# A change to a kernel

A Trainium2 kernel in raw Bass. Each change is traced through the code before it is run; then its result is given, and at the end why.

## The inputs

From the reference program:

~~~python
D_MODEL = 1024
BATCH = 1
SEQ = 512
DEPTH = 2
HEAD_DIM = 64
N_HEADS_A = 8
N_HEADS_B = 8
WIDTH_A = N_HEADS_A * HEAD_DIM
WIDTH_B = N_HEADS_B * HEAD_DIM
DILATED_CONFIGS = ((128, 1), (512, 4), (2048, 16))
SEG = 128
Q_BLOCK = 128
RET_HEADS = 4
RET_QK_DIM = D_MODEL // RET_HEADS
RET_V_DIM = 2 * D_MODEL // RET_HEADS
RET_CHUNK = 128
MLP_HIDDEN = 4 * D_MODEL
RMS_EPS = 1e-6
GN_EPS = 1e-6
EVEN_IN = 3 * WIDTH_A + 3 * WIDTH_B + N_HEADS_B
ODD_IN = 6 * D_MODEL
N_EVEN = (DEPTH + 1) // 2
N_ODD = DEPTH // 2
kernel_name = "hybrid_dilated_fox_retention_trunk"
_drawn_inputs = setup_inputs
def setup_inputs(seed: int = 0) -> dict:
    key = jax.random.key(seed)
    ks = jax.random.split(key, 12)
    f32 = jnp.float32
    out_scale = (2.0 * DEPTH) ** -0.5
    def dense(k, shape, fan_in, scale=1.0):
        return jax.random.normal(k, shape, f32) * (scale * fan_in ** -0.5)
    return {
        "x": jax.random.normal(ks[0], (BATCH, SEQ, D_MODEL), f32),
        "norm_mix_g": 1.0 + 0.02 * jax.random.normal(ks[1], (DEPTH, D_MODEL), f32),
        "norm_ffn_g": 1.0 + 0.02 * jax.random.normal(ks[2], (DEPTH, D_MODEL), f32),
        "even_w_in": dense(ks[3], (N_EVEN, D_MODEL, EVEN_IN), D_MODEL),
        "even_b_f": 2.0 + 0.5 * jax.random.normal(ks[4], (N_EVEN, N_HEADS_B), f32),
        "even_w_out": dense(ks[5], (N_EVEN, WIDTH_A + WIDTH_B, D_MODEL), WIDTH_A + WIDTH_B, out_scale),
        "odd_w_in": dense(ks[6], (N_ODD, D_MODEL, ODD_IN), D_MODEL),
        "odd_w_out": dense(ks[7], (N_ODD, 2 * D_MODEL, D_MODEL), 2 * D_MODEL, out_scale),
        "ffn_w_in": dense(ks[8], (DEPTH, D_MODEL, MLP_HIDDEN), D_MODEL),
        "ffn_w_out": dense(ks[9], (DEPTH, MLP_HIDDEN, D_MODEL), MLP_HIDDEN, out_scale),
        "final_g": 1.0 + 0.02 * jax.random.normal(ks[10], (D_MODEL,), f32),
    }
def setup_inputs(seed=0):
    import zlib
    import numpy as np
    out = dict(_drawn_inputs(seed))
    spreads = {}
    factors = {'norm_mix_g': 3.677, 'norm_ffn_g': 3.289, 'final_g': 2.927}
    for name, (base, spread) in spreads.items():
        noise = np.random.default_rng([zlib.crc32(name.encode()), seed]).standard_normal(out[name].shape)
        drawn = base * np.exp(spread * noise) if base else spread * noise
        out[name] = jnp.asarray(drawn.astype(out[name].dtype))
    for name, factor in factors.items():
        out[name] = (out[name] * factor).astype(out[name].dtype)
    return out
~~~

## The kernel

This version passes the check below. Parts that the changes do not touch are left out, as marked.

~~~python
from contextlib import ExitStack
import numpy as np
import concourse.bass as bass
from concourse import mybir
F32 = mybir.dt.float32
# ... lines 6 to 11 stand in the diff
S = 512
D = 1024
TT = S // P
KT = D // P
HD = 64
WA = 512
NHEAD = 16
NFOX = 8
RH = 4
HID = 4096
CHUNKS = HID // D
EPS = 1e-6
PASSES = ((0, 0), (0, 1), (1, 0))
NEG = -1e30
BIG = 3.0e38
PAN_O = 8
JOB_O = 4 * PAN_O + 1
DEV_O = 9
A11, A12, S1, S4, S2, S3, A22 = ("A11", "A12", "S1", "S4", "S2", "S3", "A22")
# ... lines 31 to 33 left out
VALUES = (tuple(b for _, b in FIRST), tuple(b for _, b in SECOND))
# ... lines 35 to 50 left out
QK_VALUES = tuple(value for _, value, _ in QK_ORDER)
# ... lines 52 to 147 left out
    return e_first_job(panel) + 2 * (pair % 2) + (1 - which if panel == LAST_PANEL else which)
def e_lev(job):
    return e_aev(job) - (4 if job < e_first_job(4) else 8)
def e_aev(job):
    return job + 1 if job < GATE_JOB else job
STEPS = {7: [(0, None, None, None)],
         8: [(1, 0, None, None)],
         9: [(2, 1, 0, None)],
         10: [(3, 2, 1, None)],
         11: [(4, 3, 2, 0)],
         12: [(5, 4, 3, None)],
         13: [(6, 5, 4, 1)],
         14: [(7, 6, 5, None)],
         15: [(8, 7, 6, 2)],
         16: [(9, 8, 7, None)],
         17: [(10, 9, None, 3)],
         18: [(11, 10, None, None)],
         21: [(None, None, 8, None)],
# ... lines 166 to 171 stand in the diff
OWN = (13, 15)
EARLY_KT = 6
WARM_UP = 9
P_SCALE = 2.0 ** 14
UNITS = ((3,), (2,), (1, 0))
ORDER = (3, 2, 1, 0)
OFF = {3: 0, 2: 512, 1: 896, 0: 1152}
UNIT_BLOCKS = (4, 3, 3)
UNIT_AT = (0, 8 * P, 14 * P)
POOL_PANELS = range(5, 7)
TURNS = ((0, 1), (2,))
TURN_OF = {u: d for d, units in enumerate(TURNS) for u in units}
def same_parts_before(h):
    if h == 0 or h == 8 or h in OWN:
        return None
    return h - 1 if h < 8 else h - 2
def early_split(j):
    return j - 1 in STEPS and STEPS[j - 1][0][0] is not None and j < LAST_QUERY
# ... lines 190 to 197 left out
def trunk(nc, x_in, norm_mix_g, norm_ffn_g, even_w_in, even_b_f, even_w_out, odd_w_in, odd_w_out,
# ... lines 199 to 207 left out
    with ExitStack() as ctx:
        def sb(name, shape, dt=F32):
            return ctx.enter_context(nc.sbuf_tensor(name, shape, dt))
        def sem(name):
            return ctx.enter_context(nc.semaphore(name))
        w_slots = [sb(f"w{s}", [P, 2, 4, 512], F32R) for s in range(W_SLOTS)]
        raw_at = nc.sbuf_base
        raw_tiles = sb("raw_tiles", [P, 4, 2048])
        x_at = nc.sbuf_base
        x = sb("x", [P, TT, D])
        h_at = nc.sbuf_base
        hT = [sb(f"hT_{part}", [P, KT, S], F32R) for part in ("hi", "lo")]
        arena_r_at = nc.sbuf_base
        arena_r = sb("arena_r", [P, 16, S], F32R)
        gain_at = nc.sbuf_base
        gain = sb("gain", [P, D])
        arena_at = nc.sbuf_base
        arena = sb("arena", [P, 10752])
        x_q = nc.alloc_sbuf_tensor_at("x_q", [P, TT * D], F32R, offset=x_at)
        arena_q = nc.alloc_sbuf_tensor_at("arena_q", [P, 10752], F32R, offset=arena_at)
        arena_f = nc.alloc_sbuf_tensor_at("arena_f", [P, KT * NFOX], F32, offset=arena_r_at)
        gain_q = nc.alloc_sbuf_tensor_at("gain_q", [P, D], F32R, offset=gain_at)
        v_parts = nc.alloc_sbuf_tensor_at("v_parts", [P, TT, NFOX, 3 * HD], BF16, offset=x_at)
        v_rest = [nc.alloc_sbuf_tensor_at("v_rest_a", [P, S], F32, offset=arena_r_at + 12 * S * 4),
# ... lines 232 to 237 stand in the diff
        turned_main = nc.alloc_sbuf_tensor_at("turned_main", [P, 20 * P], F16, offset=arena_at + 6656 * 4)
        turned_own = [nc.alloc_sbuf_tensor_at(f"turned_own{i}", [P, 20 * P], F16, offset=h_at + (2 + i) * 5120)
                      for i in range(2)]
        w_slots.append(nc.alloc_sbuf_tensor_at("w_raw", [P, 2, 4, 512], F32R, offset=raw_at + 4 * 4096))
        h_ops = nc.alloc_sbuf_tensor_at("h_ops", [P, 8, 2, 4, 256], F32R, offset=h_at)
        h_f = nc.alloc_sbuf_tensor_at("h_f", [P, 16384], F32, offset=h_at)
        ident = sb("ident", [P, P])
        causal = sb("causal", [P, P])
        bias_f = sb("bias_f", [NFOX, 1])
        negmax = sb("negmax", [P, 2, 4])
        den = sb("den", [P, 2, 8])
        rden = sb("rden", [P, 2, 8])
        ssum = sb("ssum", [P, 5])
        var = sb("var", [P, 4])
        rstd = sb("rstd", [P, 4])
        half_neg = sb("half_neg", [P, 1])
        gn_stats = sb("gn_stats", [P, 4, 6])
        gn_mv = sb("gn_mv", [P, 4, 2])
# ... lines 256 to 267 left out
        o_sb = [arena[:, 10240:10752], o_odd[:, :]]
        gate = arena[0:NFOX, 4096:6144].rearrange("p (s n) -> p s n", s=4)
        negc = o_sb[0][0:NFOX, :]
# ... lines 271 to 335 left out
        y_sb = arena[:, 0:2048].rearrange("p (t n) -> p t n", t=TT)
# ... lines 337 to 342 left out
        rv_parts = [arena_q[:, o:o + 2048].rearrange("p (t n) -> p t n", t=TT) for o in (4096, 6144)]
        rv_f = arena[:, 6144:8192].rearrange("p (t n) -> p t n", t=TT)
        ATT_OFF = (0, 512, 896, 1152)
        QK_BANK = (2, 3, 0, 1)
        oT = [arena_r[:, 0:8, :], arena_r[:, 8:16, :]]
        bank = [ctx.enter_context(nc.psum_tensor(f"bank{i}", [P, 512], F32)) for i in range(5)]
# ... lines 349 to 371 left out
        x_landed = [sem(f"x_landed{t}") for t in range(TT)]
# ... lines 373 to 408 left out
        gate_exp = sem("gate_exp")
        gate_ln = sem("gate_ln")
        negc_ready = sem("negc_ready")
        negc_saved = sem("negc_saved")
        table_tmp = sem("table_tmp")
        table_ready = sem("table_ready")
        bias_landed = [sem(f"bias_landed{i}") for i in range(2)]
        score_done = sem("score_done")
        logit_ready = sem("logit_ready")
        prob_ready = sem("prob_ready")
        p_hi = sem("p_hi")
        p_lo = sem("p_lo")
        p_landed = [sem(f"p_landed{d}") for d in range(len(TURNS))]
        p_own = [sem(f"p_own{d}") for d in range(len(TURNS))]
        value_rest = sem("value_rest")
        value_mid = sem("value_mid")
        value_last = sem("value_last")
        o_summed = sem("o_summed")
# ... lines 427 to 432 stand in the diff
        m_landed = [sem(f"m_landed{i}") for i in range(8)]
        m_hi = sem("m_hi")
        m_lo = sem("m_lo")
        t_made = {v: [sem(f"t_made_{v}_{half}") for half in range(2)] for v in (T1, T2, T3, T4)}
        h_copied = sem("h_copied")
        hs_hi = sem("hs_hi")
        hs_lo = sem("hs_lo")
        h_summed = sem("h_summed")
        part_copied = [sem(f"part_copied{n}") for n in range(3)]
        m_relu = sem("m_relu")
        last_relu = sem("last_relu")
        m_square = sem("m_square")
        s_made = sem("s_made")
        a_hi = sem("a_hi")
        a_lo = sem("a_lo")
        p_done = sem("p_done")
        p_added = sem("p_added")
        qa_done = sem("qa_done")
# ... lines 451 to 484 left out
        def _(sp):
            def load_x(t):
                sp.dma_start(x[:, t, :], x_tiles[t]).then_inc(x_landed[t], 16)
            def quarter(n, c, srcs):
                if n == 0:
                    pass
                else:
                    sp.wait_ge(lo_split, 4 * n + c - 3)
                for e, src in enumerate(srcs):
# ... lines 494 to 496 left out
                    sp.dma_start(dst, src).then_inc(raw_landed[c], 16)
# ... lines 498 to 513 left out
            first = e_panel(0)
            quarter(0, 0, first[0:2])
            quarter(0, 1, first[2:4])
            load_x(1)
            for c in range(2, 4):
                quarter(0, c, first[2 * c:2 * c + 2])
            load_x(2)
            load_x(3)
            with nc.allow_non_contiguous_dma(reason="eight biases, one a partition"):
                for dst, src in ((causal[:, :], c_causal), (delta, c_delta), (lncount, c_lncount),
                                 (bias_f[:, :], even_b_f.rearrange("a f -> f a"))):
                    sp.dma_start(dst, src).then_inc(const_landed, 16)
            sp.dma_start(wf[:, :, :], w_even[:, 6 * WA:6 * WA + NFOX].rearrange("(k p) n -> p k n", p=P)
                         ).then_inc(wf_landed, 16)
            def turn_parts(h):
                for units in TURNS:
                    sp.wait_ge(p_lo, 3 * h + units[-1] + 1)
                    if units[0] == 0 and h:
                        sp.wait_ge(pv_done, {13: 12, 14: 13, 15: 14}.get(h, h))
# ... lines 533 to 544 stand in the diff
                for q in range(4):
                    j = e_first_job(n) + q
                    if j != LAST_QUERY:
                        quarter(n + 2, q, e_panel(n + 2)[2 * q:2 * q + 2])
                    turn_next(STEPS.get(j, []))
            turn_next(TAIL)
            quarter(7, 3, e_panel(7)[6:8])
            sp.wait_ge(pv_done, NHEAD)
            for t in range(TT):
                load_x(t)
            def split_done(key, half):
                sp.wait_ge(m_lo, split_count(*key, half))
            def added_by(section, values, half):
                for value in values:
                    sp.wait_ge(t_made[value][half], SUM_COUNT[section, value])
            def tile_free(key, half):
                kind, n, part = key
                if (kind, n) == ("mlp", 0):
                    tile = load_tile(key)
                    if tile < 2:
                        sp.wait_ge(lo_split, 4 * (PAN_O - 1) + 2 * tile + half + 1)
                    else:
                        sp.wait_ge(job_done, JOB_O - 4)
# ... lines 568 to 583 left out
            def block_in(key):
# ... lines 585 to 587 left out
                for half in range(2):
                    tile_free(key, half)
                    dst = raws[tile][:, 1024 * half:1024 * half + 1024].rearrange("p (k n) -> p k n", k=2)
                    if kind == "qk":
                        r0 = 512 * k + 256 * half
                        for kk in range(2):
                            src = w_odd[r0 + P * kk:r0 + P * kk + P, 0:2 * D].rearrange("p (w n) -> p w n", w=2)
                            sp.dma_start(dst[:, kk].rearrange("p (w n) -> p w n", w=2),
# ... lines 596 to 606 left out
                    sp.dma_start(dst, src).then_inc(m_landed[2 * tile + half], 16)
# ... lines 608 to 610 left out
            for t in range(2):
                sp.wait_ge(xn_ready, 16 + 2 * t + 1)
                sp.dma_start(out_tiles[token_tile(4, t)], xn_end[:, t, :]).then_inc(out_saved[t], 16)
            sp.wait_ge(tile_scaled, 1)
            sp.dma_start(out_tiles[token_tile(4, 2)][:, 512:D], xn_last[:, 0, 512:D]).then_inc(out_saved[0], 16)
            sp.wait_ge(first_done, 1)
            sp.dma_start(out_tiles[token_tile(4, 2)][:, 0:512], xn_last[:, 0, 0:512]).then_inc(out_saved[0], 16)
            sp.wait_ge(first_done, 2)
            sp.dma_start(out_tiles[token_tile(4, TT - 1)][:, 0:512], xn_last[:, 1, 0:512]).then_inc(out_saved[1], 16)
            sp.wait_ge(out_saved[0], 16 * 3)
            sp.wait_ge(out_saved[1], 16 * 3)
        @block.tensor
        def _(pe):
# ... lines 624 to 695 left out
            def second_stage(g, i, t, turned=None):
                first, starts, (dg, before), _, _, _ = PRODUCTS[i]
# ... lines 698 to 742 left out
            def keep_busy(count):
                for _ in range(count):
# ... lines 745 to 776 left out
                                   start=False, stop=True)
                    col += n
                mm.then_inc(score_done, 1)
            def gather_values(h):
                if h:
                    pe.wait_ge(o_summed, h)
                pe.wait_ge(value_last, 4 if h < 8 else 8)
                for u in range(3):
                    pe.wait_ge(*landed(h, u))
                    block = UNIT_AT[u]
                    for tb in UNITS[u]:
                        for s in range(tb + 1):
                            hi = turned_of(h)[:, block:block + P]
                            lo = turned_of(h)[:, block + P * UNIT_BLOCKS[u]:block + P * UNIT_BLOCKS[u] + P]
                            block += P
                            pe.matmul(pv[:, 256 * tb:256 * tb + 3 * HD], hi, v_parts[:, s, h % 8, :],
                                      start=(s == 0), stop=False, skip_group_check=True)
                            mm = pe.matmul(pv[:, 256 * tb + HD:256 * tb + 3 * HD], lo, v_parts[:, s, h % 8, HD:3 * HD],
                                           start=False, stop=(s == tb), skip_group_check=True)
# ... lines 796 to 803 stand in the diff
            def out_part(j, ks):
                n = 6 + (j - e_first_job(6)) // 4
                w, t = (n + 1) % 2, (j - e_first_job(6)) % 4
                for k in ks:
                    if t == 0 and k % 2 == 0:
                        pe.wait_ge(lo_split, 4 * n + k // 2 + 1)
                    if j == e_first_job(6):
                        pe.wait_ge(oT_lo, k + 1)
                    for i, (a, b) in enumerate(PASSES):
                        mm = pe.matmul(bank[out_bank(j)][:, :], oT[a][:, k, P * t:P * t + P], panel_part(w, b, k),
                                       start=(k == 0 and i == 0), stop=(k == KT - 1 and i == 2))
                if ks[-1] == KT - 1:
                    mm.then_inc(job_done, 1)
            def e_job_free(j):
                if j < 2:
                    return
                p = {29: 25, 30: 26}.get(j, j - 2)
                if p == GATE_JOB:
                    pe.wait_ge(dev, 1)
# ... lines 823 to 879 left out
                q, w = j - e_first_job(n), (n + 1) % 2
                if n >= 6:
                    if k == 0 and j < 27:
                        e_job_free(j)
                    if k == 0 and j >= 27:
                        pe.wait_ge(logit_ready, 4 * NHEAD - (2 if j == 27 else 0))
                    out_part(j, [k])
                    return
                if q == 0 and k % 2 == 0:
                    pe.wait_ge(lo_split, 4 * n + k // 2 + 1)
                if E_PANELS[n][0] == "v":
                    project(j, k, lambda k, a: hT[a][:, k, P * q:P * q + P], lambda k, b: panel_part(w, b, k))
                else:
                    c = 256 * ((q + (n == LAST_PANEL)) % 2) + P * (q // 2)
                    project(j, k, lambda k, a: panel_part(w, a, k)[:, c:c + P], lambda k, b: hT[b][:, k, :])
            def attention(h, g, v, pair, n):
                if n == {2: 5, 12: 2, 14: 2, 15: 2}.get(h, 2 if h is not None else 1) and v is not None:
                    gather_values(v)
# ... lines 898 to 904 stand in the diff
                for i, (j, k) in enumerate(jobs_k):
                    k_tile(j, k)
                    for n in range(i * pieces // len(jobs_k), (i + 1) * pieces // len(jobs_k)):
                        attention(*steps[n // 10], n % 10)
            for j in range(GATE_JOB + 1, 25):
                beside(STEPS.get(j - 1, []), [(j, k) for k in range(KT)])
            last = STEPS[24]
            beside(last[0:1], [(25, 0), (25, 1), (25, 2), (25, 3), (26, 0)])
            beside(last[1:2], [(25, 4), (26, 1), (26, 2), (26, 3), (26, 4)])
            beside(TAIL[0:1], [(27, 0), (27, 1), (27, 2), (25, 5), (26, 5)])
            beside(TAIL[1:2], [(27, 3), (27, 4), (27, 5), (28, 0), (28, 1)])
            beside(TAIL[2:3], [(28, 2), (28, 3), (28, 4)])
            beside(TAIL[3:4], [(28, 5), (25, 6), (26, 6), (27, 6), (28, 6)])
            for j in range(25, 29):
                out_part(j, [KT - 1])
            for j in range(29, 33):
                e_job_free(j)
                out_part(j, range(KT))
# ... lines 923 to 929 left out
            def qk_part(h, q, part, tokens, waits):
                use = USE["qk", h, part]
                first = QK_BANK[q]
                for k in range(4):
                    if waits:
                        w_ready(use, k)
                    for i, (a, b) in enumerate(PASSES):
                        stat = w_slots[use_slot(use)][:, a, k, P * q:P * q + P]
                        if tokens is None:
# ... lines 939 to 998 left out
            def r_scores(h):
                for s in range(4):
# ... lines 1001 to 1004 left out
                    n = S - P * s
                    for k in range(2):
                        for i, (a, b) in enumerate(PASSES):
                            mm = pe.matmul(bank[s % 2][:, 0:n], rq_parts[:, a, 1, k, P * s:P * s + P],
                                           rq_parts[:, b, 0, k, S - n:S],
# ... lines 1010 to 1069 left out
            def out_product(p, i, t):
                h = 2 * p + 1
                first, starts, (_, before) = OUT_BANK[i], PRODUCTS[i][1], PRODUCTS[i][2]
# ... lines 1073 to 1130 left out
        def _(act):
            def split(n, c, slot, first_job=None):
                if first_job is not None:
                    act.wait_ge(job_done, first_job)
                act.wait_ge(raw_landed[c], 32 * n + 32)
                nc.scalar.activation(panel_quarter(slot, 0, c), raw[:, c], ACT.Copy).then_inc(hi_split, 1)
# ... lines 1137 to 1152 left out
            def half_sum(t):
                act.wait_ge(p_added, added(2 * CHUNKS - 1, 5, t - 2))
                act.wait_ge(ss_ready, 16 + TT - 2)
                if t == TT - 1:
# ... lines 1157 to 1161 left out
            def second_half_sum():
                act.wait_ge(p_added, added(2 * CHUNKS - 1, 6, 0))
                act.wait_ge(ss_ready, 16 + TT - 2)
                nc.scalar.activation(junk_end[:, 0:512], x[:, token_tile(4, 2), 0:512], ACT.Square,
                                     accum_out=ssum[:, 2:3]).then_inc(ss_ready, 1)
            def last_square(cols):
                tile, low = token_tile(4, TT - 1), cols == LOW
                act.wait_ge(ss_ready, 16 + TT - 1)
# ... lines 1170 to 1174 left out
                done = nc.scalar.activation(junk_end[:, cols], x[:, tile, cols], ACT.Square,
                                            accum_out=ssum[:, 1:2] if low else ssum[:, TT - 1:TT])
                done.then_inc(half_square if low else ss_ready, 1)
            def scaled_half(t):
# ... lines 1179 to 1181 left out
                nc.scalar.activation(half, half, ACT.Copy, scale=rstd[:, t:t + 1]).then_inc(tile_scaled if t == 2 else last_half, 1)
            def hT_parts(norm, t, blocks=range(2)):
                for b in blocks:
                    act.wait_ge(xnT_done, 8 * norm + 2 * t + b + 1)
                    c = P * token_tile(norm, t)
                    nc.scalar.activation(hT[0][:, 4 * b:4 * b + 4, c:c + P],
                                         bank[4 + 2 * (t % 2) + b][:, :].rearrange("p (k n) -> p k n", k=4),
                                         ACT.Copy).then_inc(hT_hi, 1)
            def turned_hi(norm, t, b):
                tile = token_tile(norm, t)
                c = P * (tile % 2)
                nc.scalar.activation(h_ops[:, 2 * (tile // 2) + b, 0, :, c:c + P],
                                     bank[4 + 2 * (t % 2) + b][:, :].rearrange("p (k n) -> p k n", k=4),
                                     ACT.Copy).then_inc(hT_hi, 1)
            def h_parts(norm, t):
                for b in range(2):
# ... lines 1198 to 1203 left out
                    nc.scalar.activation(f32_block(norm, t, b), src, ACT.Copy).then_inc(h_copied, 1)
            def h_sum_hi(norm, op):
                act.wait_ge(s_made, sums_of(norm) + (S1, S2, S4, S3).index(op) + 1)
                nc.scalar.activation(h_ops[:, H_BLOCK[op], 0], a_source("odd" if norm in (2, 3) else 0, op),
                                     ACT.Copy).then_inc(hs_hi, 1)
            def use_hi(key, half):
# ... lines 1210 to 1218 left out
                nc.scalar.activation(w_flat(use_slot(use), 0, half), raws[tile][:, 1024 * half:1024 * half + 1024],
                                     ACT.Copy).then_inc(m_hi, 1)
# ... lines 1221 to 1223 left out
            def qk_value_hi(n, value):
# ... lines 1225 to 1229 left out
                for half in range(2):
# ... lines 1231 to 1236 left out
                    if value == T4:
                        k = slice(2 * half, 2 * half + 2)
                        nc.scalar.activation(dst[:, k], src[:, k], ACT.Copy).then_inc(m_hi, 1)
                if value != T4:
                    nc.scalar.activation(dst, src, ACT.Copy).then_inc(m_hi, 1)
# ... lines 1242 to 1246 left out
            def part_copy(g, n, b):
# ... lines 1248 to 1255 left out
                nc.scalar.activation(hidden_part(j, b, tokens), pair_of(first, b), ACT.Copy).then_inc(part_copied[n], 1)
# ... lines 1257 to 1272 left out
            def operand_hi(g, i):
# ... lines 1274 to 1282 left out
                nc.scalar.activation(a_ring[a_slot(g, i)][:, 0], a_source(1, op), ACT.Copy).then_inc(a_hi, 1)
            def mlp(g):
# ... lines 1285 to 1349 left out
                else:
# ... lines 1351 to 1353 left out
                    half_sum(TT - 1)
# ... lines 1355 to 1360 left out
                    act.dma_start(out_tiles[token_tile(4, TT - 1)][:, 512:D], xn_last[:, 1, 512:D]).then_inc(out_saved[1], 16)
# ... lines 1362 to 1396 left out
            hT_parts(0, 0, (1,))
            split(0, 3, 1)
            hT_parts(0, 1)
            square_sum(0, 2)
            square_sum(0, 3)
            hT_parts(0, 2)
            hT_parts(0, 3)
            act.wait_ge(wf_landed, 16)
            nc.scalar.activation(wf_stack[:, :, 0:32].rearrange("p k (a n) -> p k a n", a=4),
                                 wf.rearrange("p k (a n) -> p k a n", a=1).to_broadcast([P, KT, 4, NFOX]),
                                 ACT.Copy).then_inc(wf_hi, 1)
            def exps(h, tbs):
                for tb in tbs:
                    c = ORDER.index(tb)
                    act.wait_ge(logit_ready, 4 * h + c + 1)
                    n = P * (tb + 1)
                    v = prob[:, h % 2, OFF[tb]:OFF[tb] + n]
                    pair, k = h // 2, 2 * tb + h % 2
# ... lines 1415 to 1422 stand in the diff
                    act.wait_ge(*landed(same_parts_before(g), u))
                o, n = OFF[UNITS[u][0]], P * UNIT_BLOCKS[u]
                nc.scalar.activation(hi_of(g, u), prob[:, g % 2, o:o + n], ACT.Copy, scale=P_SCALE).then_inc(p_hi, 1)
            def step(h, g, v, pair, next_split=None):
                for u in range(3):
                    if g is not None:
                        parts_hi(g, u)
                if h is not None:
                    exps(h, UNITS[0])
                if next_split is not None:
# ... lines 1433 to 1439 stand in the diff
            def split_for(j):
                n = (j - 1) // 4 if j > GATE_JOB else 0
                q = j - e_first_job(n)
                split(n + 1, q, n % 2, e_first_job(n) if q == 0 else None)
            def value_second(j):
                q = value_count(j) % 4
                act.wait_ge(value_rest, value_count(j) + 1)
                nc.scalar.activation(v_parts[:, q, :, 2 * HD:3 * HD], v_rest[j // 17].rearrange("p (h n) -> p h n", h=NFOX),
                                     ACT.Copy).then_inc(value_mid, 1)
            for n, (kind, i) in enumerate(E_PANELS):
                for q in range(4):
                    j = e_first_job(n) + q
                    if j == LAST_QUERY or early_split(j):
                        pass
                    elif n < 6:
                        split_for(j)
                    elif n == 7 and q < 2:
                        w_hi(0, 0, q)
                    if kind == "v" and q or n in (1, 5) and q == 0:
                        value_second(3 if n == 1 else j - 1)
                    if kind == "v":
# ... lines 1461 to 1465 left out
                        nc.scalar.activation(v_parts[:, q, :, HD:2 * HD], bank[e_bank(j)][:, :].rearrange("p (h n) -> p h n", h=NFOX),
                                             ACT.Copy).then_inc(aev, 1)
                    if kind == "qk":
# ... lines 1469 to 1473 left out
                        for head, own in enumerate(ROWS):
                            if which == 0:
                                last = nc.scalar.activation(q_stack[own, st, head, :], src[own, :], ACT.Copy,
                                                            scale=HD ** -0.5)
                                if j == LAST_QUERY and head == 0:
                                    last.then_inc(last_query, 1)
                            else:
                                for rows in ROWS:
                                    last = nc.scalar.activation(k_stack[rows, st, head, :], src[own, :], ACT.Copy)
# ... lines 1483 to 1485 left out
                if n == 0:
                    act.wait_ge(job_done, GATE_JOB + 1)
                    nc.scalar.activation(gate[:, 2, :], bank[GATE_JOB % 2][32:GATE_COLS, :], ACT.Copy
                                         ).then_inc(gate_low, 1)
                    act.wait_ge(gate_abs, 1)
                    nc.scalar.activation(gate[:, 2, :], gate[:, 1, :], ACT.Exp, scale=-1.0).then_inc(gate_exp, 1)
# ... lines 1492 to 1504 left out
            def qk_copy(h, n):
                sums, value = QK_SUMS[h], (B11, T1, T2)[n]
                if n == 1:
                    act.wait_ge(p_done, product_done(("qk", h, value)))
                    nc.scalar.activation(qf[:, 1, :, HIGH], bank[sums["Y"]][:, :].rearrange("p (k n) -> p k n", k=2),
                                         ACT.Copy).then_inc(qk_copied[1], 1)
                    return
                for m in range(2):
                    act.wait_ge(p_done, product_done(("qk", h, value), m))
                    nc.scalar.activation(qf[:, n // 2, m, LOW], bank[sums["X"][m]][:, 0:256], ACT.Copy,
                                         scale=-1.0 if n else 1.0).then_inc(qk_copied[n], 1)
            def qk_part_hi(h, part):
                act.wait_ge(qk_summed, 4 * (h - 1) + (1, 2, 4)[part])
                w, tokens = ((0, LOW), (1, LOW), (1, HIGH))[part]
                nc.scalar.activation(rq_parts[:, 0, w, :, tokens], qf[:, w, :, tokens], ACT.Copy).then_inc(qk_hi, 1)
            def qk_last_hi(h, m):
                act.wait_ge(p_done, product_done(("qk", h, T4), m))
                nc.scalar.activation(rq_parts[:, 0, 0, m, HIGH], bank[QK_SUMS[h]["X"][m]][:, 0:256], ACT.Copy).then_inc(qk_hi, 1)
# ... lines 1523 to 1527 left out
            def r_qk_hi(h, q):
                act.wait_ge(qk_done, 4 * h + q + 1)
                src = bank[QK_BANK[q]]
                nc.scalar.activation(rq_parts[:, 0, q // 2, q % 2, :], src[:, :], ACT.Copy).then_inc(qk_hi, 1)
            def r_att_hi(h, s):
                o, n = ATT_OFF[s], S - P * s
                act.wait_ge(att_prod, 4 * h + s + 1)
                nc.scalar.activation(att_parts[:, 0, o:o + n], att_tmp[:, s % 2, 0:n], ACT.Copy).then_inc(att_hi, 1)
            def r_scale(h, t):
# ... lines 1537 to 1539 left out
                nc.scalar.activation(y_sb[:, t, :], y_sb[:, t, :], ACT.Copy,
                                     scale=gn_rstd[:, t:t + 1]).then_inc(y_ready, 1)
            def turned_copy(h, n):
# ... lines 1543 to 1548 left out
                nc.scalar.activation(dst, src, ACT.Copy).then_inc(y_copied, 1)
            def out_operand_hi(p, i):
# ... lines 1551 to 1563 left out
                nc.scalar.activation(out_ring[i % 3][0], a_source("out", op), ACT.Copy).then_inc(oa_hi, 1)
            def third_part_hi():
                act.wait_ge(third_made, 1)
                act.wait_ge(qk_done, 4)
                nc.scalar.activation(h_ops[:, H_BLOCK_A21, 0], third_tmp, ACT.Copy).then_inc(third_hi, 1)
            def vg_copy(h, n, b):
# ... lines 1570 to 1577 left out
                nc.scalar.activation(dst, bank[first + b][:, :], ACT.Copy).then_inc(vg_copied[n], 1)
            def r_v_hi(h, t):
# ... lines 1580 to 1585 left out
                nc.scalar.activation(rv_parts[0][:, t, :], src, ACT.Copy).then_inc(v_hi, 1)
# ... lines 1587 to 1589 left out
            def r_head(h):
                vg = [("vg", h, v) for _, v in FIRST]
# ... lines 1592 to 1657 left out
            def r_out(p):
                h, weights = 2 * p + 1, [("out", p, v) for _, v in SECOND]
# ... lines 1660 to 1693 left out
        def _(dve):
# ... lines 1695 to 1702 left out
            def normed(norm, t, half=None):
# ... lines 1704 to 1708 left out
                c = slice(0, D) if half is None else slice(512 * half, 512 * half + 512)
# ... lines 1710 to 1726 left out
            def last_add(cols):
# ... lines 1728 to 1733 left out
                v, low = x[:, token_tile(4, TT - 1), cols], cols == LOW
                nc.vector.tensor_tensor(v, bank[FIRST_X + (not low)][:, 0:256], v, ALU.add
                                        ).then_inc(last_added if low else p_added, 1)
            def joined_variance(part):
# ... lines 1738 to 1741 left out
                dve.wait_ge(ss_ready, 16 + TT - 1)
# ... lines 1743 to 1745 left out
            def last_variance(part):
# ... lines 1747 to 1753 left out
                else:
                    dve.wait_ge(ss_ready, 16 + TT)
                dve.wait_ge(sum_joined, part + 1)
                own = ssum[:, 1:2] if part == 1 else ssum[:, TT - 1:TT]
                dst, done = (ssum[:, 0:1], sum_joined) if part == 1 else (var[:, TT - 1:TT], var_ready)
# ... lines 1759 to 1807 left out
            nc.vector.tensor_tensor_reduce(out=junk[:, 512:D], in0=x[:, 0, 512:D], in1=x[:, 0, 512:D], scale=1.0 / D,
# ... lines 1809 to 1836 left out
            def logits(h, u):
# ... lines 1838 to 1846 left out
                for tb in UNITS[u]:
                    n = P * (tb + 1)
                    c = ORDER.index(tb)
                    if h < 8:
                        tab = table[:, h % 2, S - n:S]
                    else:
                        tab = table[:, h % 2, 0:n] if tb else first_block[:, :]
                        dve.wait_ge(mask_made, 4 * (h - 8) + (4, 4, 3, 1)[tb])
                    nc.vector.tensor_tensor_reduce(
                        out=prob[:, h % 2, OFF[tb]:OFF[tb] + n], in0=bank[2 + (3 * h + u) % 2][:, col:col + n],
                        in1=tab, scale=-1.0, scalar=BIG, op0=ALU.add, op1=ALU.min,
                        accum_out=negmax[:, h % 2, c:c + 1]).then_inc(logit_ready, 1)
                    col += n
            def parts_lo(g, u):
                dve.wait_ge(p_hi, 3 * g + u + 1)
                o, n = OFF[UNITS[u][0]], P * UNIT_BLOCKS[u]
                nc.vector.scalar_tensor_tensor(out=lo_of(g, u), in0=prob[:, g % 2, o:o + n], scalar=P_SCALE, in1=hi_of(g, u),
                                               op0=ALU.mult, op1=ALU.subtract).then_inc(p_lo, 1)
            def value_sum(h):
                pair = h // 2
# ... lines 1867 to 1873 stand in the diff
                nc.vector.tensor_reduce(out, parts, mybir.AxisListType.X, ALU.add).then_inc(o_summed, 1)
                if h % 2 == 0:
                    dve.wait_ge(prob_ready, 8 * (pair + 1))
                    if pair >= 2:
                        dve.wait_ge(o_norm, pair - 1)
                    nc.vector.reciprocal(rden[:, pair % 2, :], den[:, pair % 2, :]).then_inc(rden_ready, 1)
                elif h == NHEAD - 1:
                    dve.wait_ge(rden_ready, pair + 1)
                    dve.wait_ge(o_summed, h + 1)
                    heads = o_sb[pair % 2].rearrange("p (k n) -> p k n", k=8)
                    nc.vector.tensor_tensor(heads, heads, rden[:, pair % 2, :].rearrange("p (k o) -> p k o", o=1).to_broadcast([P, 8, HD]),
# ... lines 1885 to 1891 stand in the diff
                st, src = (2 * E_PANELS[5][1] + (j - e_first_job(5)) // 2) % 2, bank[j % 2]
                own = ROWS[head]
                done = nc.vector.scalar_tensor_tensor(
                    out=q_stack[ROWS[1 - head], st, head, :], in0=src[own, :], scalar=HD ** -0.5,
                    in1=q_stack[own, st, head, :].bitcast(F32), op0=ALU.mult, op1=ALU.subtract)
                done.then_inc(lev, 1)
            def step(h, g, v, pair):
                if h in (14, 15):
                    logits(h, 0)
                    value_sum(v)
                    logits(h, 1)
                    parts_lo(g, 0)
                    logits(h, 2)
                    parts_lo(g, 1)
                    parts_lo(g, 2)
                else:
                    if h is not None:
                        logits(h, 0)
                    if g is not None:
                        for u in range(3):
                            parts_lo(g, u)
                    if h is not None:
                        logits(h, 1)
                    if v is not None:
# ... lines 1916 to 1928 stand in the diff
                                        bank[e_bank(j)][:, :].rearrange("p (h n) -> p h n", h=NFOX),
                                        v_parts[:, c % 4, :, HD:2 * HD], ALU.subtract).then_inc(value_rest, 1)
            for n, (kind, i) in enumerate(E_PANELS):
                for q in range(4):
                    j = e_first_job(n) + q
                    if j == LAST_QUERY:
                        dve.wait_ge(last_query, 1)
                        query_lo(j, 0)
                        dve.wait_ge(aev, e_aev(LAST_QUERY))
                        query_lo(j, 1)
                        for st in STEPS[j]:
                            step(*st)
                        continue
                    if kind != "out" and n + 1 not in POOL_PANELS:
                        split(n + 1, q, n % 2)
                    if kind == "v":
                        value_rest_of(j)
                    if kind == "qk":
# ... lines 1947 to 1967 left out
                    if kind == "out" and i == 1:
                        variance(1, q)
                        normed(1, q)
                        if q == TT - 1:
# ... lines 1972 to 2063 left out
            def mlp(g):
                stage, last, start = 2 * g, g % CHUNKS == CHUNKS - 1, 2 * (g // CHUNKS) + 1
                if g % CHUNKS == 0:
                    h_sum(start, S1)
                    h_parts(start, TT - 1)
# ... lines 2069 to 2233 left out
            def att_product(h, s):
                n = S - P * s
# ... lines 2236 to 2248 left out
            def att_low(h, s):
                o, n = ATT_OFF[s], S - P * s
# ... lines 2251 to 2345 left out
            def r_head(h):
                vg = [("vg", h, v) for _, v in FIRST]
# ... lines 2348 to 2422 left out
            def r_out(p):
                h, weights = 2 * p + 1, [("out", p, v) for _, v in SECOND]
# ... lines 2425 to 2504 left out
                h_parts(3, TT - 2)
# ... lines 2506 to 2513 left out
        def _(pool):
# ... lines 2515 to 2523 left out
            def inv_std(norm, tiles=range(TT)):
# ... lines 2525 to 2538 left out
            def bias_table(h):
                if h >= 2:
                    pool.wait_ge(logit_ready, 4 * (h - 1))
                if h >= 8:
                    pool.dma_start(table[:, h % 2, :], negc_dram[h - 8:h - 7, :].to_broadcast([P, S])
# ... lines 2544 to 2552 left out
                pool.wait_ge(lo_split, 4 * n + c)
                nc.gpsimd.tensor_tensor(panel_quarter((n + 1) % 2, 1, c), raw[:, c],
                                        panel_quarter((n + 1) % 2, 0, c).bitcast(F32), ALU.subtract).then_inc(lo_split, 1)
            def mask(h, tb, dst=None):
                own = table[:, h % 2, P * tb:P * tb + P]
                nc.gpsimd.tensor_tensor(own if dst is None else dst, own, causal[:, :], ALU.add).then_inc(mask_made, 1)
            def first_masks(h):
                pool.wait_ge(bias_landed[h % 2], 16 * ((h - 8) // 2 + 1))
                mask(h, TT - 1)
                pool.wait_ge(logit_ready, 4 * h)
                mask(h, 0, first_block[:, :])
            def later_masks(h):
                pool.wait_ge(logit_ready, 4 * h + 1)
                mask(h, 2)
                pool.wait_ge(logit_ready, 4 * h + 2)
                mask(h, 1)
            def normalise(pair):
                pool.wait_ge(rden_ready, pair + 1)
                pool.wait_ge(o_summed, 2 * (pair + 1))
# ... lines 2572 to 2577 stand in the diff
            bias_table(0)
            bias_table(1)
            pool.wait_ge(negc_ready, 1)
            pool.dma_start(negc_dram, negc).then_inc(negc_saved, 16)
            bias_table(2)
            bias_table(3)
            bias_table(4)
# ... lines 2585 to 2594 stand in the diff
            later_masks(8)
            first_masks(9)
# ... lines 2597 to 2606 stand in the diff
            bias_table(12)
            later_masks(11)
            split_lo(5, 2)
            value_third(5)
            bias_table(13)
            first_masks(12)
            split_lo(5, 3)
            value_third(6)
            split_lo(6, 0)
            value_third(7)
            split_lo(6, 1)
            later_masks(12)
            split_lo(6, 2)
            first_masks(13)
            bias_table(14)
            normalise(4)
            later_masks(13)
            first_masks(14)
            bias_table(15)
# ... lines 2626 to 2737 left out
def constants():
    p = np.arange(P)[:, None]
    j = np.arange(S)[None, :]
    eye = np.eye(P, dtype=np.float32)
    causal = np.where(np.arange(P)[None, :] > p, NEG, 0.0).astype(np.float32)
    dist = p + (S - P) - j
# ... lines 2744 to 2751 left out
def kernel(**inputs):
# ... lines 2753 to 2760 left out
    args.append(nc.dram_tensor("out_0", (1, S, D), F32, kind="ExternalOutput").ap())
    negc_dram = nc.dram_tensor("negc_dram", (NFOX, S), F32, kind="Internal").ap()
# ... lines 2763 to 2765 left out
~~~

## The check

Each version is built for the chip and then run in the instruction-level simulator with its race detector on. The run must end, and the outputs must be finite and agree with the reference within bounds. A version can fail by a data race, a semaphore race, a deadlock, NaN or inf, wrong values, a read of memory that it has not written, or a refusal by the build. The simulator fills memory that was never written with NaN and refuses most reads of bytes that still belong to an earlier tile.

## Change 1, to the kernel above

~~~diff
--- before.py
+++ after.py
@@ -6,6 +6,7 @@
 F32R = mybir.dt.float32r
 BF16 = mybir.dt.bfloat16
 F16 = mybir.dt.float16
+U16 = mybir.dt.uint16
 ALU = mybir.AluOpType
 ACT = mybir.ActivationFunctionType
 P = 128
@@ -166,6 +167,7 @@
          22: [(12, 11, 9, None)],
          23: [(13, 12, 10, 4)],
          24: [(14, 13, 11, None), (15, 14, 12, 5)]}
+BY_DMA = range(0, 4)
 LAST_QUERY = 24
 LAST_PANEL = 5
 TAIL = [(None, 15, 13, None), (None, None, 14, 6), (None, None, 15, None), (None, None, None, 7)]
@@ -232,6 +234,9 @@
                   nc.alloc_sbuf_tensor_at("v_rest_f", [P, S], F32, offset=arena_at + 10240 * 4)]
         first_block = nc.alloc_sbuf_tensor_at("first_block", [P, P], F32, offset=arena_r_at + 6 * S * 4)
         o_odd = nc.alloc_sbuf_tensor_at("o_odd", [P, S], F32, offset=arena_r_at + 7 * S * 4)
+        o_planes = nc.alloc_sbuf_tensor_at("o_planes", [P, 2, TT, P], U16, offset=arena_r_at + 4 * S * 4)
+        o_turned = nc.alloc_sbuf_tensor_at("o_turned", [P, 2, S], U16, offset=arena_r_at + 5 * S * 4)
+        o_raw = nc.alloc_sbuf_tensor_at("o_raw", [P, 4, S], F32, offset=arena_r_at + 8 * S * 4)
         parts_r = nc.alloc_sbuf_tensor_at("parts_r", [P, 20 * P], F16, offset=arena_r_at + 13 * S * 4)
         parts_f = nc.alloc_sbuf_tensor_at("parts_f", [P, 20 * P], F16, offset=arena_at + 8960 * 4)
         parts_own = [nc.alloc_sbuf_tensor_at(f"parts_own{i}", [P, 20 * P], F16, offset=h_at + i * 5120) for i in range(2)]
@@ -427,6 +432,9 @@
         pv_done = sem("pv_done")
         rden_ready = sem("rden_ready")
         o_norm = sem("o_norm")
+        o_parted = sem("o_parted")
+        o_landed = sem("o_landed")
+        o_joined = sem("o_joined")
         oT_done = sem("oT_done")
         oT_hi = sem("oT_hi")
         oT_lo = sem("oT_lo")
@@ -533,12 +541,20 @@
                     o, n = UNIT_AT[units[0]], 2 * sum(UNIT_BLOCKS[u] for u in units)
                     sp.dma_start_transpose(turned_of(h)[:, o:o + P * n].rearrange("p (k n) -> p k n", n=P),
                                            parts_of(h)[:, o:o + P * n]).then_inc(landed(h, units[0])[0], 16)
+            def turn_pair(pair):
+                sp.wait_ge(o_parted, 2 * pair + 2)
+                if pair:
+                    sp.wait_ge(o_joined, 2 * pair)
+                sp.dma_start_transpose(o_turned.rearrange("p e (t n) -> p (e t) n", n=P),
+                                       o_planes.rearrange("p e t n -> p (e t n)")).then_inc(o_landed, 16)
             def turn_next(steps):
-                for h, g, v, _ in steps:
+                for h, g, v, pair in steps:
                     if (h, g) == (1, 0):
                         turn_parts(0)
                     if v is not None and v + 1 < NHEAD:
                         turn_parts(v + 1)
+                    if pair in BY_DMA:
+                        turn_pair(pair)
             panel(1, e_panel(1))
             panel(2, e_panel(2))
             for n in range(1, 6):
@@ -796,8 +812,7 @@
                 mm.then_inc(pv_done, 1)
             def turn_output(pair):
                 pe.wait_ge(o_norm, pair + 1)
-                if pair:
-                    pe.wait_ge(oT_lo, pair)
+                pe.wait_ge(oT_lo, pair)
                 for t in range(TT):
                     mm = pe.transpose(bank[7][:, P * t:P * t + P], o_sb[pair % 2][:, P * t:P * t + P], ident[:, :])
                 mm.then_inc(oT_done, 1)
@@ -898,7 +913,7 @@
                 at = {12: (4, 6, 8), 13: (1, 4, 7), 14: (4, 6, 8), 15: (2, 4, 6)}.get(h, (0, 3, 6))
                 if n in at and h is not None:
                     scores_unit(h, at.index(n))
-                if n == 5 and pair is not None:
+                if n == 5 and pair is not None and pair not in BY_DMA:
                     turn_output(pair)
             def beside(steps, jobs_k):
                 pieces = 10 * len(steps)
@@ -1415,8 +1430,13 @@
                     nc.scalar.activation(v, v, ACT.Exp, bias=negmax[:, h % 2, c:c + 1], scale=-1.0,
                                          accum_out=den[:, pair % 2, k:k + 1]).then_inc(prob_ready, 1)
             def output_hi(pair):
-                act.wait_ge(oT_done, pair + 1)
-                nc.scalar.activation(oT[0][:, pair, :], bank[7][:, :], ACT.Copy, scale=P_SCALE ** -1).then_inc(oT_hi, 1)
+                if pair in BY_DMA:
+                    act.wait_ge(o_joined, 2 * pair + 2)
+                    source = o_raw[:, pair, :]
+                else:
+                    act.wait_ge(oT_done, pair - 3)
+                    source = bank[7][:, :]
+                nc.scalar.activation(oT[0][:, pair, :], source, ACT.Copy, scale=P_SCALE ** -1).then_inc(oT_hi, 1)
             def parts_hi(g, u):
                 act.wait_ge(prob_ready, 4 * g + (1, 2, 4)[u])
                 if same_parts_before(g) is not None:
@@ -1433,7 +1453,9 @@
                     split_for(next_split)
                 if h is not None:
                     exps(h, UNITS[1])
-                if pair is not None:
+                if pair and pair - 1 in BY_DMA:
+                    output_hi(pair - 1)
+                if pair is not None and pair not in BY_DMA:
                     output_hi(pair)
                 if h is not None:
                     exps(h, UNITS[2])
@@ -1867,7 +1889,7 @@
                 if h == 0:
                     dve.wait_ge(negc_saved, 16)
                 elif pair >= 2 and h % 2 == 0:
-                    dve.wait_ge(oT_done, pair - 1)
+                    dve.wait_ge(*((o_parted, 2 * pair - 2) if pair - 2 in BY_DMA else (oT_done, pair - 5)))
                 dve.wait_ge(pv_done, h + 1)
                 out = o_sb[pair % 2].rearrange("p (t e n) -> p t e n", t=TT, e=2)[:, :, h % 2, :]
                 parts = pv.rearrange("p (t a) -> p t a", t=TT)[:, :, 0:3 * HD].rearrange("p t (w n) -> p t n w", w=3)
@@ -1885,7 +1907,8 @@
                                             ALU.mult).then_inc(o_norm, 1)
             def output_lo(pair):
                 dve.wait_ge(oT_hi, pair + 1)
-                nc.vector.scalar_tensor_tensor(out=oT[1][:, pair, :], in0=bank[7][:, :], scalar=P_SCALE ** -1,
+                source = o_raw[:, pair, :] if pair in BY_DMA else bank[7][:, :]
+                nc.vector.scalar_tensor_tensor(out=oT[1][:, pair, :], in0=source, scalar=P_SCALE ** -1,
                                                in1=oT[0][:, pair, :].bitcast(F32), op0=ALU.mult,
                                                op1=ALU.subtract).then_inc(oT_lo, 1)
             def query_lo(j, head):
@@ -1916,13 +1939,15 @@
                         value_sum(v)
                     if h is not None:
                         logits(h, 2)
-                if pair is not None:
+                if pair and pair - 1 in BY_DMA:
+                    output_lo(pair - 1)
+                if pair is not None and pair not in BY_DMA:
                     output_lo(pair)
             def value_rest_of(j):
                 c = value_count(j)
                 dve.wait_ge(aev, e_aev(j))
                 if c == 4:
-                    dve.wait_ge(oT_done, 3)
+                    dve.wait_ge(o_parted, 6)
                 elif c:
                     dve.wait_ge(value_last, c)
                 nc.vector.tensor_tensor(v_rest[c // 4].rearrange("p (h n) -> p h n", h=NFOX),
@@ -2572,6 +2597,18 @@
                 heads = o_sb[pair % 2].rearrange("p (k n) -> p k n", k=8)
                 nc.gpsimd.tensor_tensor(heads, heads, rden[:, pair % 2, :].rearrange("p (k o) -> p k o", o=1).to_broadcast([P, 8, HD]),
                                         ALU.mult).then_inc(o_norm, 1)
+                if pair in BY_DMA:
+                    pool.wait_ge(o_norm, pair + 1)
+                    if pair:
+                        pool.wait_ge(o_landed, 16 * pair)
+                    words = o_sb[pair % 2].bitcast(U16).rearrange("p (t n e) -> p t n e", t=TT, e=2)
+                    for e in range(2):
+                        nc.gpsimd.tensor_copy(o_planes[:, e, :, :], words[:, :, :, e]).then_inc(o_parted, 1)
+            def join_words(pair):
+                pool.wait_ge(o_landed, 16 * pair + 16)
+                words = o_raw[:, pair, :].bitcast(U16).rearrange("p (n e) -> p n e", e=2)
+                for e in range(2):
+                    nc.gpsimd.tensor_copy(words[:, :, e], o_turned[:, e, :]).then_inc(o_joined, 1)
             for c in range(4):
                 value_third(c)
             pool.wait_ge(const_landed, 16 * 4)
@@ -2585,10 +2622,12 @@
             normalise(0)
             bias_table(5)
             bias_table(6)
+            join_words(0)
             normalise(1)
             bias_table(7)
             pool.wait_ge(negc_saved, 16)
             bias_table(8)
+            join_words(1)
             normalise(2)
             first_masks(8)
             bias_table(9)
@@ -2597,10 +2636,12 @@
             bias_table(10)
             later_masks(9)
             split_lo(5, 0)
+            join_words(2)
             normalise(3)
             first_masks(10)
             bias_table(11)
             later_masks(10)
+            join_words(3)
             split_lo(5, 1)
             value_third(4)
             first_masks(11)
~~~

### Trace

1. Hunks in order.
- `U16`; `BY_DMA = range(0, 4)`.
- New aliases in `arena_r`, 2048 bytes a row: `o_planes` row 4, `o_turned` row 5, `o_raw` rows 8 to 11.
- Semaphores `o_parted`, `o_landed`, `o_joined`.
- SP: `turn_pair`, a transposing DMA `o_planes` to `o_turned`.
- PE: the `oT_lo` wait is unconditional; `turn_output` runs for pairs 4 to 7 only.
- ACT `output_hi` and DVE `output_lo`: pairs 0 to 3 read `o_raw`, one pair-step later; `oT_done` counts shift.
- DVE: waits changed in `value_sum` and `value_rest_of`.
- Pool: `normalise` splits words into `o_planes`; `join_words` writes `o_raw`.

2. Layout. `o_planes` is 2·4·128·2 = 2048 bytes, `o_turned` 2·512·2 = 2048, `o_raw` 8192. Printed neighbours: `first_block` row 6, `o_odd` row 7, `v_rest_a` row 12, `parts_r` rows 13 to 15. `oT[0]` is rows 0 to 7 and `oT[1]` rows 8 to 15. So `oT[1][:, pair]` holds the same bytes as `o_raw[:, pair]`, and `oT[0][:, 4]` and `oT[0][:, 5]` cover `o_planes` and `o_turned`. No new space is taken.

3. Data. Plane e, block t holds half-word e of `o_sb[p, 128t+n]`. The transpose puts it at `o_turned[n, e, 128t+p]`, and the join puts it in half e of word 128t+p on partition n. That is the PE transpose's result. The copies are uint16 to uint16, and both halves of each word are written before `o_joined` reaches 2·pair+2.

4. Legality. The Trainium skill, DMA: Bandwidth & Descriptors, asks of a DMA transpose an SP or ACT queue, an SBUF destination, a 2-byte dtype (it names bf16 and fp16) and 32-byte alignment. It warns of two transposing streams; `turn_pair` shares the SP stream with `turn_parts`. On uint16 by name the Trainium skill does not say. The Pool copies touch SBUF only.

5. Reuse of rows 4 and 5 between pairs. Split p waits `o_landed >= 16*pair`, so transpose p−1 has read `o_planes`. Transpose p waits `o_joined >= 2*pair`, so join p−1 has read `o_turned`. One transfer at a time is in flight on `o_landed`, since split p gates transpose p. The split waits on its own `o_norm`, pair+1: 1 to 4, all posted by Pool.

6. `oT_done` counts. PE now posts 1, 2, 3, 4 for pairs 4 to 7. `output_hi` waits pair−3 = 1 to 4. `value_sum` for pair 6 waits 1 (pair 4 read `o_sb[0]`), and for pair 7 waits 2. For pairs 2 to 5 it waits `o_parted` 2, 4, 6, 8, the end of the split of pair−2. `value_rest_of` at c = 4 overwrites `v_rest_f` (arena 10240, which is `o_sb[0]`) after `o_parted >= 6`, the split of pair 2. All match.

7. Order of outputs. Pairs stand in steps 11 (0), 13 (1), 15 (2), 17 (3), 23 (4), 24 (5), and the tail (6, 7). `output_hi` runs: 13 gives 0, 15 gives 1, 17 gives 2, 23 gives 3 then 4. `oT_hi` and `oT_lo` still count 1 to 8 in pair order.

8. Is `turn_output(4)` waiting on `oT_lo >= 4` a cycle? `output_lo(3)` ends DVE step 23, after `logits(13, 2)` and `value_sum(10)`. On PE, h = 13 has `at = (1, 4, 7)`, so `scores_unit(13, 2)` comes at n = 7, and `turn_output(4)` at n = 5.
- `attention` is called with `*steps[n // 10], n % 10`, so n runs 0 to 9 in order; n = 5 precedes n = 7.
- PE blocks at n = 5 until `oT_lo >= 4`.
- DVE step for h = 13 takes the else branch: `logits(13,0)`, `parts_lo`, `logits(13,1)`, `value_sum(10)`, `logits(13,2)`, then `output_lo(3)`.
- `logits(13, 2)` reads `bank[2 + (3*13+2) % 2]`, the scores of unit 2, which PE writes only at n = 7.

9. Which entry does PE run with pair 4? `beside(STEPS.get(j - 1, []), ...)` at j = 24 takes `STEPS[23] = (13, 12, 10, 4)` whole: h = 13, pair = 4. The DVE call for step 23 is left out, but the `LAST_QUERY` branch shows `step(*st)` with the whole tuple, and `step` takes h and pair from one tuple. The wait lines at the head of `logits` are left out. The printed read of the score bank needs the `score_done` increment that ends `scores_unit`, as in the passing version, where it was the only printed signal for scores.

10. Why did the old code not block? The old wait at pair 4 was also `oT_lo >= 4`, but `output_lo(3)` ran in step 17, long before. The change moved it behind `logits(13, 2)` in the same step as `turn_output(4)`. In the old order `output_lo(4)` followed `logits(13, 2)` harmlessly, because only `turn_output(5)` needed it. Now PE at n = 5 waits on DVE's `output_lo(3)`, DVE's in-order queue holds that behind `logits(13, 2)`, and that needs PE's n = 7. The cycle closes.

11. Check of the branch text. The diff context shows `value_sum(v)`, `if h is not None: logits(h, 2)`, then at the outer indent `if pair and pair - 1 in BY_DMA: output_lo(pair - 1)`. `pair - 1 in BY_DMA` parses as (pair−1) in range: 3 is in it. No other step carries pair 4, and steps 19 and 20 are absent from `STEPS`, so no earlier `output_lo(3)` exists; `oT_lo` stands at 3 after step 17.

12. Can anything fail before step 23?
- `join_words(0)` precedes `normalise(1)` on Pool and needs transpose 0, issued by SP at step 11 after `turn_parts(3)`. That needs `pv_done >= 3` and `p_lo` of head 3 (step 11). `bias_table(7)` follows and serves step 14. `normalise(1)` needs `o_summed >= 4` (step 12). No cycle.
- `output_hi(2)` in step 17 needs `join_words(2)`, behind `later_masks(9)` (logits of step 16) and `split_lo(5, 0)`, whose `hi_split` wait is left out. Panel 5 quarter 0 is split by ACT at j = 17, or early in step 16, ahead of step 17's tail.
- In-place alias: `output_lo` reads `o_raw` and writes `oT[1]` element for element, after `oT_hi`, which follows ACT's read.
- Earlier users of rows 4, 5 and 8 to 11: `arena_f` covers 256 bytes of row 0 only; the remaining arena views are in left-out lines.
- `oT[0][:, 4]` overwrites `o_planes` after `output_hi(3)` waited `o_joined >= 8`, which follows transpose 3.

13. Weighing. The new DMA and Pool path is ordered on every printed line. A refusal of the uint16 transpose or a race with an unseen alias is possible but unsupported by printed lines. The cycle of steps 8 to 11 holds on every schedule: PE stops at `oT_lo >= 4` with the value at 3, DVE stops in `logits(13, 2)`. The run should end in a deadlock at step 23.

Verdict before the run: it deadlocks (chance of passing: 6 in 100).

### Result

The version deadlocked.

~~~text
DeadlockException: Deadlock detected!
simulate(): machine quiescent with 45 timeline(s) still parked — deadlock:
  core 0 I-12432: parked on SemWait { wait: SyncWait { sync_type: semaphore, id: 160, ant_name: Some("score_done"), wait_mode: sem_ge_imm, wait_value: Some(42), wait_reg: None }, receive_overhead_ns: 11 }
  core 0 I-14841: parked on SemWait { wait: SyncWait { sync_type: semaphore, id: 161, ant_name: Some("logit_ready"), wait_mode: sem_ge_imm, wait_value: Some(56), wait_reg: None }, receive_overhead_ns: 35 }
  core 0 I-2052: parked on SemWait { wait: SyncWait { sync_type: semaphore, id: 181, ant_name: Some("oT_lo"), wait_mode: sem_ge_imm, wait_value: Some(4), wait_reg: None }, receive_overhead_ns: 29 }
~~~

## Trying a fix

Steps 8 to 11 found it. `oT_lo` 4 is `turn_output(4)` at n = 5; `score_done` 42 = 3*13 + 3 is `logits(13, 2)`, ahead of `output_lo(3)`. `logit_ready` 56 is likely `first_masks(14)`, a follower. Pair 3 never reads `bank[7]`, so only pairs 5 to 7 need the wait.

~~~diff
--- before.py
+++ after.py
@@ -813,5 +813,6 @@
             def turn_output(pair):
                 pe.wait_ge(o_norm, pair + 1)
-                pe.wait_ge(oT_lo, pair)
+                if pair - 1 not in BY_DMA:
+                    pe.wait_ge(oT_lo, pair)
                 for t in range(TT):
                     mm = pe.transpose(bank[7][:, P * t:P * t + P], o_sb[pair % 2][:, P * t:P * t + P], ident[:, :])
~~~

Pair 4 becomes the first user of `bank[7]` here, as pair 0 was in the passing version, which had no such wait. PE then reaches n = 7 and `logits(13, 2)` runs. `turn_output(5)` waits for 5, posted at the end of DVE step 23, so no cycle returns. A later left-out wait on the shortened `oT_done` count, or a race over rows 4, 5 and 8 to 11, remains possible but has no printed support. Chance of passing: 84 in 100.

The patched version passed the check.

The pass confirms that dropping the wait for pair 4 removes the deadlock; the version was not run on a chip. It is a cure: pair 3 leaves nothing in `bank[7]` to protect, and pairs 5 to 7 keep the wait. Pair 4 is the first pair to use `bank[7]`, not its first user: `hT_parts` reads `bank[4 + 2 * (t % 2) + b]`, which is `bank[7]` for odd t and b = 1. That use also came before pair 0 in the passing version. Nothing of the change is given up. `turn_output(4)` could instead be placed after n = 7, behind `scores_unit(13, 2)`; that was not tried.

## Why change 1 failed

The rule comes from the code: an engine does not pass a `wait_ge` until the count arrives, so a wait must not stand, in its engine's order, ahead of anything that the increment it waits for needs. Before the change the same wait was harmless, because `output_lo(3)` ran in step 17.

A chip would hang too (not run): the cycle holds on every schedule, and the Trainium skill, Debugging Trainium Hangs, lists unsatisfiable semaphore waits as a cause of hangs.

The trace in hindsight. Steps 8 to 10 decided it, with the right cause. Step 9 rested on the left-out waits of `logits` and the left-out DVE call for step 23; the parked waits agree with both, though the message names no engine.

Step 10 is false in "only `turn_output(5)` needed it": `out_part` also waits `oT_lo >= k + 1`, which is 5 at k = 4. Step 8 is inexact in saying that `output_lo(3)` ends DVE step 23: `output_lo(4)` follows it in the same step. The cycle is unaffected by either.

Step 12 rested on left-out aliases and the left-out wait of `split_lo`. The patched version keeps the DMA and Pool path and passes, so the build accepts the uint16 transpose and the simulator reported no race there. That transpose on a chip is not run.

To carry over. When a change moves an increment to a later step, find every wait on that count and check whether the waiting engine still has to produce something that stands ahead of the increment in the other engine's queue. Check also whether the wait still guards anything once the reader has moved to another buffer.
